# A change to a kernel

A Trainium2 kernel in raw Bass. Each change is traced through the code before it is run; then its result is given, and at the end why.

## The inputs

From the reference program:

~~~python
D_MODEL = 1024
BATCH = 1
SEQ = 256
DEPTH = 2
GRID_W = 64
CTX_LEN = 256
N_MIXERS = 4
DIFF_MIXER = 0
NA_MIXER = 1
GQA_MIXER = 2
CONV_MIXER = 3
HEAD_DIM = 64
ATTN_SCALE = HEAD_DIM ** -0.5
DIFF_HEADS = D_MODEL // (2 * HEAD_DIM)
NA_HEADS = D_MODEL // HEAD_DIM
NA_WR = 8
NA_WC = 16
NA_QC = 16
NA_KC = NA_QC + NA_WC
GQA_Q_HEADS = D_MODEL // HEAD_DIM
GQA_KV_HEADS = 4
GQA_GROUP = GQA_Q_HEADS // GQA_KV_HEADS
ROPE_THETA = 10000.0
Q_BLOCK = 128
CONV_WIDTH = 3
N_EXPERTS = 16
N_GROUPS = 4
GROUP_SIZE = N_EXPERTS // N_GROUPS
GROUP_SCORE_TOPK = 2
TOPK_GROUPS = 1
TOP_K = 2
EXPERT_FF = 512
NORM_EPS = 1e-6
NEG_INF = -1e30
kernel_name = 'hybrid_interleaved_diffusion_trunk_shared_router_moe'
_drawn_inputs = setup_inputs
def setup_inputs(seed: int = 0) -> dict:
    key = jax.random.key(seed)
    keys = iter(jax.random.split(key, 64))
    def nrm(shape, scale):
        return jax.random.normal(next(keys), shape, jnp.float32) * scale
    def gain(shape):
        return 1.0 + nrm(shape, 0.02)
    n_a, n_b, n_c, n_d = (len(range(m, DEPTH, N_MIXERS)) for m in range(N_MIXERS))
    d = D_MODEL
    fan = d ** -0.5
    return {
        'x': nrm((BATCH, SEQ, d), 1.0),
        'c': nrm((BATCH, d), 1.0),
        'ctx': nrm((BATCH, CTX_LEN, d), 1.0),
        'c_ctx': nrm((d,), 1.0),
        'ada_w': nrm((DEPTH, d, 6 * d), 0.5 * fan),
        'ada_b': nrm((DEPTH, 6 * d), 0.02),
        'norm1_g': gain((DEPTH, d)),
        'norm2_g': gain((DEPTH, d)),
        'final_norm_g': gain((d,)),
        'diff_w_qkv': nrm((n_a, d, 3 * d), fan),
        'diff_w_o': nrm((n_a, d, d), fan),
        'diff_lambda_q1': nrm((n_a, HEAD_DIM), 0.1),
        'diff_lambda_k1': nrm((n_a, HEAD_DIM), 0.1),
        'diff_lambda_q2': nrm((n_a, HEAD_DIM), 0.1),
        'diff_lambda_k2': nrm((n_a, HEAD_DIM), 0.1),
        'diff_subln_g': gain((n_a, 2 * HEAD_DIM)),
        'na_w_qkv': nrm((n_b, d, 3 * d), fan),
        'na_w_o': nrm((n_b, d, d), fan),
        'na_rpb': nrm((n_b, NA_HEADS, 2 * NA_WR - 1, 2 * NA_WC - 1), 0.1),
        'gqa_w_qkv': nrm((n_c, d, (GQA_Q_HEADS + 2 * GQA_KV_HEADS) * HEAD_DIM), fan),
        'gqa_w_o': nrm((n_c, GQA_Q_HEADS * HEAD_DIM, d), fan),
        'gqa_q_norm_g': gain((n_c, HEAD_DIM)),
        'gqa_k_norm_g': gain((n_c, HEAD_DIM)),
        'conv_w_in': nrm((n_d, d, 3 * d), fan),
        'conv_w': nrm((n_d, CONV_WIDTH, d), CONV_WIDTH ** -0.5),
        'conv_w_out': nrm((n_d, d, d), fan),
        'router_w': nrm((d, N_EXPERTS), fan),
        'router_bias': nrm((N_EXPERTS,), 0.01),
        'moe_w_gate': nrm((DEPTH, N_EXPERTS, d, EXPERT_FF), fan),
        'moe_w_up': nrm((DEPTH, N_EXPERTS, d, EXPERT_FF), fan),
        'moe_w_down': nrm((DEPTH, N_EXPERTS, EXPERT_FF, d), EXPERT_FF ** -0.5),
    }
def setup_inputs(seed=0):
    import zlib
    import numpy as np
    out = dict(_drawn_inputs(seed))
    spreads = {}
    factors = {'final_norm_g': 9.164, 'diff_subln_g': 3.757, 'na_rpb': 25.848}
    for name, (base, spread) in spreads.items():
        noise = np.random.default_rng([zlib.crc32(name.encode()), seed]).standard_normal(out[name].shape)
        drawn = base * np.exp(spread * noise) if base else spread * noise
        out[name] = jnp.asarray(drawn.astype(out[name].dtype))
    for name, factor in factors.items():
        out[name] = (out[name] * factor).astype(out[name].dtype)
    return out
~~~

## The kernel

This version passes the check below. Parts that the changes do not touch are left out, as marked.

~~~python
import math
from contextlib import ExitStack
import numpy as np
import concourse.bass as bass
from concourse import mybir
F32 = mybir.dt.float32
F32R = mybir.dt.float32r
I32 = mybir.dt.int32
ALU = mybir.AluOpType
ACT = mybir.ActivationFunctionType
X_AXIS = mybir.AxisListType.X
P = 128
D = 1024
KC = D // P
SEQ = 256
CTX = 256
LAYERS = 2
TILES = (SEQ + CTX) // P
CTX_TILES = CTX // P
# ... lines 20 to 46 left out
TILES_OF = [list(range(TILES)), list(range(CTX_TILES, TILES))]
CONST_PARTS = [("ident", P), ("mirror", P), ("before", P), ("slot", SLOTS), ("half", 1), ("block", BLK_COLS), ("sort", N_EXP), ("rev_expert", N_EXP),
# ... lines 49 to 54 left out
CONST_COLS = _at
VEC_ROWS = {"c_ctx": (0, 8), "c": (8, 16), "norm1": (16, 32), "norm2": (32, 48), "subln": (48, 49)}
N_VEC = 49
def constants():
# ... lines 59 to 63 left out
    put("ident", np.eye(P))
# ... lines 65 to 68 left out
    put("half", (p // SLOTS)[:, None] - GROUPS)
# ... lines 70 to 89 left out
def build_trunk(nc, x, c, ctx, c_ctx, ada_w, ada_b, norm1_g, norm2_g, final_norm_g, diff_w_qkv, diff_w_o,
# ... lines 91 to 93 left out
    with ExitStack() as stack:
# ... lines 95 to 107 left out
        tm_ctx = over("tm_ctx", SET_KB[0] + 40, [P, CTX_TILES, D])
# ... lines 109 to 111 left out
        tm_lat = over("tm_lat", SET_KB[1] + 8, [P, TILES - CTX_TILES, D])
# ... lines 113 to 130 left out
        cst = sb("cst", [P, CONST_COLS])
# ... lines 132 to 150 left out
        ps = stack.enter_context(nc.psum_tensor("ps", [P, 8, 512], F32))
# ... lines 152 to 155 left out
        def tm(l, t):
            if l == 0:
                return tm_all[:, t]
            return tm_ctx[:, t] if t < CTX_TILES else tm_lat[:, t - CTX_TILES]
# ... lines 160 to 164 left out
        def row(l, piece, t):
            s = int(t >= CTX_TILES)
# ... lines 167 to 196 left out
        def const(name, n=None):
            lo, hi = CONST_AT[name]
            return cst[:, lo:hi]
        ident = const("ident")
# ... lines 201 to 228 left out
        s_ht = [[sem(f"h_turned_{l}_{s}") for s in range(2)] for l in range(LAYERS)]
# ... lines 230 to 275 left out
        m_ga = [[sem(f"block_gathered_{l}_{b}") for b in range(2)] for l in range(LAYERS)]
        m_sc = [[sem(f"block_scattered_{l}_{b}") for b in range(2)] for l in range(LAYERS)]
        s_yl = [[sem(f"expert_rows_loaded_{l}_{b}") for b in range(2)] for l in range(LAYERS)]
# ... lines 279 to 294 left out
        for l in range(LAYERS):
# ... lines 296 to 305 left out
            def add_qkv(g, slot):
                last = max(n for n, (gg, _) in enumerate(jobs) if gg == g)
# ... lines 308 to 312 left out
                    add_ada(a, slot)
                add_qkv(0, 0)
                add_ada(ADA_QKV, 1)
                for g in range(1, 6):
                    add_qkv(g, 2 * (g % 2))
                    add_ada(ADA_QKV + 2 * g - 1, 1)
                    add_ada(ADA_QKV + 2 * g, 1)
                add_ada(ADA_QKV + 11, 1)
                for a, slot in enumerate((0, 1, LATE_STRIP, LATE_STRIP + 1)):
                    add_ada(ADA_ATT + a, slot)
                for j in range(2):
                    add_ada(ADA_ATT + 4 + j, LATE_STRIP + j)
                    add_wo(j)
                for a in range(ADA_ATT + 6, 2 * ADA):
                    add_ada(a, LATE_STRIP + a % 2)
            else:
                for i, g in enumerate(groups):
                    add_qkv(g, (i + 2) % 3)
                for j in range(2):
                    add_wo(j)
            strips.append(plan_l)
            at.append(index)
        def strip(l, j):
            return STRIP_AT[strips[l][j][4]]
        def before_in_slot(l, slot, j):
            return max((i for i in range(j) if strips[l][i][4] == slot), default=None)
        def expert_part(w, which):
            return expert_sets[:, which, w, :].rearrange("p (k n) -> p k n", n=D if w == 2 else STRIP)
        def gate_and_up(which, k, g):
            return (extra[:] if which == "extra" else expert_sets[:, which, 0:2])[:, :, k * STRIP + g * FG:k * STRIP + (g + 1) * FG]
        def wait_strip(eng, l, j):
            slot = strips[l][j][4]
            eng.wait_ge(s_ld[slot], 16 * sum(entry[4] == slot for entry in sum(strips[:l], []) + strips[l][:j + 1]))
        qkv_pos = []
        for l in range(LAYERS):
            gs = list(dict.fromkeys(g for g, _ in qkv_jobs[l]))
            qkv_pos.append([(gs.index(g), sum(gg == g for gg, _ in qkv_jobs[l][:n]), g not in
                             [gg for gg, _ in qkv_jobs[l][n + 1:]]) for n, (g, _) in enumerate(qkv_jobs[l])])
        HALF_STRIPS = 2 * 6
        HALF_INPUTS = [4, 4]
        def split_weights(eng, l, p, half):
            g = qkv_jobs[l][[pos[0] for pos in qkv_pos[l]].index(p)][0]
            st = at[l]["qkv", g]
            number = HALF_STRIPS * l + 2 * p + half
            high = w_high[(2 * p + half) % 3][:]
            ks = slice(half * KC // 2, (half + 1) * KC // 2)
            if eng is nc.scalar:
                wait_strip(eng, l, st)
                if half == 1 and p > 0:
                    eng.wait_ge(s_half, 6 * l + p)
                elif p > 1:
                    first = [pos[0] for pos in qkv_pos[l]].index(p - 1)
                    eng.wait_ge(s_qm[l], first)
                eng.copy(high, strip(l, st)[:, ks]).then_inc(s_whi, 1)
            else:
                eng.wait_ge(s_whi, number + 1)
                eng.tensor_tensor(w_low[:, strips[l][st][4], ks], strip(l, st)[:, ks], high,
                                  ALU.subtract).then_inc(s_wlo, 1)
        def split_inputs(eng, l, s, half):
            ks, cols = slice(half * KC // 2, (half + 1) * KC // 2), slice(s * CTX, s * CTX + (CTX, SEQ)[s])
            number = sum(HALF_INPUTS[:l]) + 2 * s + half
            if eng is nc.scalar:
                for copied in (s_heA, s_heD):
                    eng.wait_ge(copied[l], s * KC // 2 + (half + 1) * KC // 4)
                eng.copy(x_high[:, ks, cols], hT[:, ks, cols]).then_inc(s_xhi, 1)
            else:
                eng.wait_ge(s_xhi, number + 1)
                eng.tensor_tensor(x_low[:, ks, cols], hT[:, ks, cols], x_high[:, ks, cols],
                                  ALU.subtract).then_inc(s_xlo, 1)
        STREAM_BANKS = [(0, 1, 2, 3), (2, 3, 6, 7)]
        def stream_in(eng, l, s):
            for half in range(2):
                j = 2 * half + (eng is nc.vector)
                eng.wait_ge(s_ht[l][s], j + 1)
                for c in range(2):
                    k = 2 * j + c
                    src = ps[:, STREAM_BANKS[s][j], c * 2 * P:(c + 1) * 2 * P]
                    dst = hT[:, k, s * 2 * P:(s + 1) * 2 * P]
                    shift, scale = mod[:, l, k, s:s + 1], mod[:, l, KC + k, s:s + 1]
                    if eng is nc.scalar:
# ... lines 393 to 399 stand in the diff
            copies, index = [], []
            for g, t in qkv_jobs[l]:
                if l == 0 and g < 4 and t >= CTX_TILES:
                    n_dve += 1
                    copies.append(("dve", s_qeD[l], n_dve))
                else:
                    n_act += 1
                    copies.append(("act", s_qeA[l], n_act))
                index.append(n_qk if g < 4 else None)
                n_qk += g < 4
            qkv_copy.append(copies)
            qk_index.append(index)
        N_QK = [sum(i is not None for i in qk_index[l]) for l in range(LAYERS)]
        units = [[(t, h) for t in TILES_OF[0] for h in range(DIFF_HEADS)],
                 [(t, 2 * g + c) for g in range(NA_HEADS // 2) for t in TILES_OF[1] for c in range(2)]]
        HEAD_PAIRS = NA_HEADS // 2
        def row_sums(u):
            return att[:, u % 4:u % 4 + 2, 4 * (u // 4 % 2) + 2:4 * (u // 4 % 2) + 3]
        def inverse_sums(u, n=1):
            return att[:, u % 4:u % 4 + n, 4 * (u // 4 % 2) + 3:4 * (u // 4 % 2) + 4]
        def mod_banks(a):
            return (6, 7) if a < ADA_ATT else (6, 6)
        def key_tiles(t):
            return CTX_TILES if t < CTX_TILES else TILES
        NT = [len(t) for t in TILES_OF]
        HALF = D // 2
        def scaled(l, m):
            return sum(NT[:l]) + m + 1
        N_KEPT = [4, 2]
        def gate_set(p):
            return p if p < EXTRA else "extra" if p == EXTRA else (p - 1) % 3
        def nth_load(w, p):
            used = [q for q in range(N_EXP) if (q % 3 if w == 2 else gate_set(q)) == (p % 3 if w == 2 else gate_set(p))]
            return used.index(p) + 1, len(used)
        VECTOR_LOADS = 7
        LATE_LOADS = 6
        block = stack.enter_context(nc.Block())
        @block.sync
        def _(sp):
            def small(dst, src):
                sp.dma_start(dst, src).then_inc(s_small, 16)
            small(cst[:], consts)
            small(vec_rows[8:16, :], c.rearrange("a (r p) -> (a r) p", p=P))
            small(vec_rows[0:8, :], c_ctx.rearrange("(r p) -> r p", p=P))
            small(vec_rows[16:32, :], norm1_g.rearrange("l (r p) -> (l r) p", p=P))
            small(vec_rows[32:48, :], norm2_g.rearrange("l (r p) -> (l r) p", p=P))
            small(vec_rows[48:49, :], diff_subln_g)
            small(adab_rows[0:96, :], ada_b.rearrange("l (r p) -> (l r) p", p=P))
            def load_strip(l, j):
                src, g, _, _, slot = strips[l][j]
                last = before_in_slot(l, slot, j)
                if last is not None:
                    _, _, used, value, _ = strips[l][last]
                    sp.wait_ge(used, value)
                sp.dma_start(strip(l, j), src.rearrange("(k p) n -> p k n", p=P)[:, :, g * STRIP:(g + 1) * STRIP]) \
                    .then_inc(s_ld[slot], 16)
            for j in range(2):
                load_strip(0, j)
            sp.dma_start(resid[:, 0:CTX_TILES], ctx.rearrange("a (t p) d -> p (a t) d", p=P)).then_inc(s_x, 16)
            sp.dma_start(resid[:, CTX_TILES:TILES], x.rearrange("a (t p) d -> p (a t) d", p=P)).then_inc(s_x, 16)
            for j in range(2, ADA_QKV + 1):
                load_strip(0, j)
            for i, v in enumerate((diff_lambda_q1, diff_lambda_k1, diff_lambda_q2, diff_lambda_k2)):
                sp.dma_start(lam_in[:, i, :], v.broadcast_to([P, HD])).then_inc(s_late, 16)
            sp.dma_start(rbias[:], router_bias.partition_broadcast(P)).then_inc(s_late, 16)
            sp.dma_start(rw[:], router_w.rearrange("(k p) e -> p k e", p=P)).then_inc(s_late, 16)
            def load_rows(l, targets):
                for i, piece, s in targets:
                    src = bass.AP(mod_dram[l], (piece * KC * 2 + s) * P, [[0, P], [2 * P, KC], [1, P]])
                    sp.dma_start(rows[:, i].rearrange("p (k n) -> p k n", n=P), src).then_inc(s_rows, 16)
            late = at[0]["ada", ADA_ATT + 2]
            for j in range(ADA_QKV + 1, late):
                load_strip(0, j)
            sp.wait_ge(s_modR, 1)
            sp.dma_start(mod_dram[0].ap(), mod_rows[:]).then_inc(s_modD, 16)
            sp.wait_ge(s_qm[0], len(qkv_jobs[0]))
            load_strip(0, late)
            sp.wait_ge(s_modD, 16)
            sp.wait_ge(s_qt[0], N_QK[0])
            load_strip(0, late + 1)
# ... lines 480 to 569 left out
            _, n1 = load_experts(1)
# ... lines 571 to 576 left out
        def _(pool):
# ... lines 578 to 585 left out
            for l in range(LAYERS):
# ... lines 587 to 593 left out
                def gather(b, idx=None):
                    idx = gather_idx[:, b:b + 1] if idx is None else idx
# ... lines 596 to 660 left out
        def _(act):
# ... lines 662 to 687 left out
            for l in range(LAYERS):
# ... lines 689 to 697 left out
                else:
                    for m in range(CTX_TILES, TILES):
                        weigh_first(0, m)
                    for t in range(CTX_TILES, TILES):
                        act.wait_ge(s_cb[0], t + 1)
                        norm1(1, t)
                def copy_turned(m, g, t):
# ... lines 705 to 710 left out
                    q_to, t0 = (qT, t) if l == 0 else (q_lat, t - CTX_TILES)
                    act.copy(q_to[:, kk, t0 * P:(t0 + 1) * P], src).then_inc(s_qc[l], 1)
                last = None
                for n, (g, t) in enumerate(qkv_jobs[l]):
                    pos, job, is_last = qkv_pos[l][n]
                    if l == 1 and n == CTX_TILES:
# ... lines 717 to 721 left out
                    if qkv_copy[l][n][0] == "act":
                        m = qk_index[l][n]
                        act.wait_ge(s_qm[l], n + 1)
                        if m is None:
# ... lines 726 to 732 left out
                    if last is not None:
# ... lines 734 to 737 left out
                if last is not None:
# ... lines 739 to 775 left out
                else:
                    def copy_probs1(u):
# ... lines 778 to 781 left out
                        cols = slice((t - CTX_TILES) * P, (t - CTX_TILES + 1) * P)
# ... lines 783 to 865 left out
                if l == 0:
                    for half in range(2):
                        split_weights(act, 1, 0, half)
                for m in range(2):
                    weigh_first(l, m)
                if l == 0:
                    for t in range(CTX_TILES):
# ... lines 873 to 880 left out
        def _(dve):
# ... lines 882 to 940 left out
            for l in range(LAYERS):
# ... lines 942 to 950 left out
                if l == 0:
                    for half in range(2):
                        split_weights(dve, l, 0, half)
# ... lines 954 to 961 left out
                else:
                    for t in range(CTX_TILES, TILES):
                        add_experts(0, t)
                    for t in range(CTX_TILES, TILES):
                        norm1(1, t)
                for n, (g, t) in enumerate(qkv_jobs[l]):
# ... lines 968 to 973 left out
                    if l == 1 and n == CTX_TILES:
# ... lines 975 to 984 left out
                    lo = CONST_AT["cos"][0] + 32 * (t - CTX_TILES)
                    cos = cst[:, lo:lo + 32].unsqueeze(1).to_broadcast([P, 16, 32])
                    lo = CONST_AT["sin"][0] + 32 * (t - CTX_TILES)
                    sin = cst[:, lo:lo + 32].unsqueeze(1).to_broadcast([P, 16, 32])
# ... lines 989 to 1042 left out
                else:
# ... lines 1044 to 1054 left out
                    for u in range(U + 8):
                        if u < U:
                            t, h = units[1][u]
                            lo = 2 - 2 * (t - CTX_TILES)
# ... lines 1059 to 1084 left out
                def finish_row(m):
# ... lines 1086 to 1095 left out
                    stt(logit_rows[:, cols], ps[:, 6, cols], stat[:, 3, t:t + 1], logit_shift[:, int(t >= CTX_TILES)],
# ... lines 1097 to 1194 left out
                step(ts(out_of, out_of, const("half"), None, ALU.add))
# ... lines 1196 to 1201 left out
                    is_at, part_of = (t[0:1] for t in (ahead, by_expert))
                    def bcast(row, axis):
                        return row.unsqueeze(axis).to_broadcast([1, N_EXP, N_EXP])
                    step(dve.tensor_reduce(pos, is_at, X_AXIS, ALU.add))
                    step(tt(is_at, bcast(pos, 1), bcast(const("block")[0:1, 0:N_EXP], 2), ALU.is_equal))
                    step(tt(part_of, is_at, bcast(nb[0:1], 1), ALU.mult))
                    step(dve.tensor_reduce(blocks, part_of, X_AXIS, ALU.add))
                    step(tt(part_of, is_at, bcast(const("block")[0:1, 0:N_EXP], 1), ALU.mult))
                    step(dve.tensor_reduce(order, part_of, X_AXIS, ALU.add))
                    step(dve.tensor_tensor_scan(cum, blocks, blocks, 0.0, ALU.add, ALU.max))
                    step(dve.tensor_copy(plan[:, 2 + N_EXP:], order))
                half_n = rt[0:1, 8, 0:1]
                step(ts(half_n, cum[0:1, N_EXP - 1:], 0.5, 0.25, ALU.mult, ALU.add))
                step(ts(half_n, half_n, ROUND, None, ALU.add))
                step(ts(half_n, half_n, -ROUND, None, ALU.add))
                step(dve.tensor_copy(plan[:, 1:1 + N_EXP], cum[0:1]))
                sync(dve.tensor_copy(plan[:, 1 + N_EXP:2 + N_EXP], half_n), s_idx[l])
                up = ps[:, 0, FG:2 * FG]
                def turn_block_in(b):
                    dve.transpose(blk_inT, blk_in[b].rearrange("p (j k) -> p k j", k=KC)).then_inc(m_xt[l], 1)
                dve.sem_inc(m_ac[l], 1)
                dve.sem_inc(m_at[l], 1)
                dve.wait_ge(m_ga[l][0], 16)
                turn_block_in(0)
                pairs = dve.value_load(plan[0:1, N_EXP + 1:N_EXP + 2], min_val=N_EXP // 2, max_val=(MAX_BLOCKS + 1) // 2)
                with dve.Fori(0, pairs) as j:
                    for b in range(2):
                        dve.wait_ge(m_ga[l][1 - b], 16 * j + 16 + 16 * b)
                        dve.wait_ge(m_gu[l], 2 * j + b + 1)
                        turn_block_in(1 - b)
                        dve.wait_ge(m_si[l], 2 * j + b + 1)
                        dve.wait_ge(m_at[l], 2 * j + b + 1)
                        tt(blk_act, up, blk_silu, ALU.mult).then_inc(m_ac[l], 1)
                        dve.wait_ge(m_ac[l], 2 * j + b + 2)
                        dve.wait_ge(m_dn[l], 2 * j + b + 1)
                        dve.transpose(blk_actT, blk_act.rearrange("p (j k) -> p k j", k=FF // P)).then_inc(m_at[l], 1)
                if l == 0:
                    for half in range(2):
                        split_weights(dve, 1, 0, half)
                for m in range(2):
                    add_experts(l, m)
                if l == 0:
                    for t in range(CTX_TILES):
                        norm1(1, t)
            dve.wait_ge(s_sq, squares("2 of 1") + 3 * NT[1] - 1)
            dve.wait_ge(s_fg, 16)
            sync(mean_square(stat[:, 1, 0:TILES], stat[:, 0, 0:TILES], D), s_fms)
            dve.wait_ge(s_frt, 1)
            step(dve.reciprocal(stat[:, 3, 0:TILES], stat[:, 2, 0:TILES]))
            for m, t in enumerate(TILES_OF[1]):
                stt(heads_out(1, t), resid[:, t], stat[:, 3, t:t + 1], rows[:, GAIN_ROW], ALU.mult, ALU.mult).then_inc(s_fin, 1)
        @block.tensor
        def _(pe):
            def turn(dst, src, rows_n=P):
                return pe.transpose(dst, src, ident[0:rows_n, 0:rows_n])
            def turn_mirrored(dst, src):
                return pe.matmul(dst, src, const("mirror"), start=True, stop=True)
            pe.wait_ge(s_small, 16 * VECTOR_LOADS)
            turn(ps[:, 7, 0:N_VEC], vec_rows[0:N_VEC, :], N_VEC).then_inc(s_vec_t, 1)
            turn(ps[:, 7, P:P + 96], adab_rows[0:96, :], 96).then_inc(s_vec_t, 1)
            pe.wait_ge(s_cond, 2)
            pe.wait_ge(s_v, 2)
            pe.wait_ge(s_set, 1)
            def mod_products(a):
                wait_strip(pe, 0, at[0]["ada", a])
                if a >= 1:
                    pe.wait_ge(s_adc, a)
                    pe.wait_ge(s_adr, a)
                if a == ADA:
                    pe.wait_ge(s_modR, 1)
                for k in range(KC):
                    q = 32 * (k % 4)
                    mm = pe.matmul(ps[q:q + 32, mod_banks(a)[0], :], cond[:, k, :], strip(0, at[0]["ada", a])[:, k, :],
                                   start=(k < 4), stop=(k >= 4), skip_group_check=True)
                mm.then_inc(s_ada, 1)
            def mod_turn(a):
                pe.wait_ge(s_adc, a + 1)
                for k in range(4):
                    mm = turn(ps[:, mod_banks(a)[1], k * P:(k + 1) * P], mod_part[:, k * P:(k + 1) * P])
                mm.then_inc(s_adt, 1)
# ... lines 1282 to 1288 stand in the diff
                def turn_stream(s):
                    pe.wait_ge(s_xn[l], CTX_TILES * (s + 1))
                    if s == 1:
                        for copied in (s_heA, s_heD):
                            pe.wait_ge(copied[l], KC // 2)
                        if l == 0:
                            pe.wait_ge(s_adr, ADA_QKV)
                    for j, bank in enumerate(STREAM_BANKS[s]):
                        for c in range(2):
                            for t in range(2):
                                mm = turn(ps[:, bank, (2 * c + t) * P:(2 * c + t + 1) * P],
                                          tm(l, 2 * s + t)[:, (2 * j + c) * P:(2 * j + c + 1) * P])
                        mm.then_inc(s_ht[l][s], 1)
                def turn_qk(n):
                    m = qk_index[l][n]
                    _, copied, value = qkv_copy[l][n]
                    pe.wait_ge(copied, value)
                    if m >= 2:
                        pe.wait_ge(s_qc[l], m - 1)
                    mirrored = l == 1 and qkv_jobs[l][n][0] < 2
                    for k in range(4):
                        mm = (turn_mirrored if mirrored else turn)(ps[:, 4 + m % 2, k * P:(k + 1) * P],
                                  tm(l, 0)[:, (m % 2) * STRIP + k * P:(m % 2) * STRIP + (k + 1) * P])
                    mm.then_inc(s_qt[l], 1)
                for n, (g, t) in enumerate(qkv_jobs[l]):
                    if n == 0:
# ... lines 1315 to 1321 stand in the diff
                    if n >= 2:
                        kind, copied, value = qkv_copy[l][n - 2]
                        pe.wait_ge(copied, value)
                    pos, job, is_last = qkv_pos[l][n]
                    half_strip = HALF_STRIPS * l + 2 * pos
                    for k in range(KC):
                        half = k // (KC // 2)
                        if k % (KC // 2) == 0:
                            if pos == 0:
                                pe.wait_ge(s_xlo, sum(HALF_INPUTS[:l]) + 2 * (t // CTX_TILES) + half + 1)
                            if job == 0:
                                pe.wait_ge(s_wlo, half_strip + half + 1)
                        tok = slice(t * P, (t + 1) * P)
                        high = w_high[(2 * pos + half) % 3][:, k % (KC // 2), :]
                        low = w_low[:, strips[l][st][4], k, :]
                        for i, (x_part, w_part) in enumerate(((x_high, high), (x_high, low), (x_low, high))):
                            mm = pe.matmul(ps[:, n % 2], x_part[:, k, tok], w_part, start=(k == 0 and i == 0),
                                           stop=(k == KC - 1 and i == 2))
                        if k == KC // 2 - 1 and is_last:
                            mm.then_inc(s_half, 1)
                    mm.then_inc(s_qm[l], 1)
                    if n >= 1 and qk_index[l][n - 1] is not None:
                        turn_qk(n - 1)
                    if l == 0:
                        a = ADA_QKV + n // 2
                        if n == 0:
                            for copied in (s_heA, s_heD):
                                pe.wait_ge(copied[0], KC)
                        if n % 2 == 0:
                            if a == ADA:
                                modulation_rows(0)
                            mod_products(a)
                        else:
                            mod_turn(a)
                if qk_index[l][-1] is not None:
                    turn_qk(len(qkv_jobs[l]) - 1)
                pe.wait_ge(s_qc[l], N_QK[l])
                for _, copied, value in qkv_copy[l][-2:]:
                    pe.wait_ge(copied, value)
                if l == 0:
                    def scores(u):
                        t, h = units[0][u]
                        nk = key_tiles(t) * P
                        if u >= 2:
                            pe.wait_ge(s_ex[0], 2 * (u - 1))
                        for cc in range(2):
                            dims = slice(cc * HD, (cc + 1) * HD)
                            mm = pe.matmul(ps[:, 2 * (u % 2) + cc, 0:nk], qT[dims, h, t * P:(t + 1) * P],
                                           kT[dims, h, 0:nk], start=True, stop=True)
                        mm.then_inc(s_sc[0], 1)
                    def turn_probs(u):
                        t, h = units[0][u]
                        pe.wait_ge(s_pr, u + 1)
                        if u >= 2:
                            pe.wait_ge(s_pc[0], u - 1)
                        for k in range(key_tiles(t)):
                            mm = turn(ps[:, (4, 7)[u % 2], k * P:(k + 1) * P], hT[:, 2 * (u % 3), k * P:(k + 1) * P])
                        mm.then_inc(s_pt[0], 1)
                    def attend(u):
                        t, h = units[0][u]
                        nk = key_tiles(t)
                        pe.wait_ge(s_pc[0], u + 1)
                        if u >= 1:
                            pe.wait_ge(s_oe[0], u)
                        for k in range(nk):
                            mm = pe.matmul(ps[:, 5, 0:2 * HD], hT[:, 6 + u % 2, k * P:(k + 1) * P],
                                           val[:, k, h * 2 * HD:(h + 1) * 2 * HD], start=(k == 0), stop=(k == nk - 1))
                        mm.then_inc(s_pv[0], 1)
                    U = len(units[0])
                    for u in range(U + 3):
                        if u < U:
                            scores(u)
                        if u % ATT_STEP == 0 and u // ATT_STEP < 2 * ADA - ADA_ATT:
                            mod_products(ADA_ATT + u // ATT_STEP)
                        if 2 <= u < U + 2:
                            turn_probs(u - 2)
                        if u >= 3:
                            attend(u - 3)
                        if u % ATT_STEP == 1 and u // ATT_STEP < 2 * ADA - ADA_ATT:
                            a = ADA_ATT + u // ATT_STEP
# ... lines 1402 to 1404 left out
                else:
                    def scores1(pair):
                        if pair >= 4:
                            pe.wait_ge(s_ex[1], pair - 2)
                        for u in (pair, pair + 1):
                            t, h = units[1][u]
                            dims = slice(h % 2 * HD, (h % 2 + 1) * HD)
                            pe.matmul(ps[:, u % 4], q_lat[dims, h // 2, (t - CTX_TILES) * P:(t - CTX_TILES + 1) * P], kT[dims, h // 2, :],
# ... lines 1413 to 1420 left out
                    def broadcast_sums(g):
# ... lines 1422 to 1424 left out
                        for u in range(4 * g, 4 * g + 4):
                            t, h = units[1][u]
                            pe.matmul(ps[h % 2 * HD:(h % 2 + 1) * HD, 5 + g % 2, SEQ + (t - CTX_TILES) * P:SEQ + (t - CTX_TILES + 1) * P],
                                      inverse_sums(u).rearrange("p a b -> p (a b)").to_broadcast([P, HD]), ident, start=True, stop=True,
# ... lines 1429 to 1434 left out
                                mm = pe.matmul(ps[c * HD:(c + 1) * HD, 5 + g % 2, 0:SEQ], val[:, k, h * HD:(h + 1) * HD],
                                               prob_T[:, g % 2, c, k], start=(k == 0), stop=(k == TILES - 1), skip_group_check=True)
                        if keys[-1] == TILES - 1:
                            mm.then_inc(s_pv[1], 1)
                    U = len(units[1])
                    for u in range(0, U + 8, 2):
                        if u < U:
                            scores1(u)
                        if 3 <= u < U + 3:
                            turn_probs1(u - 3)
                        if u >= 8 and u % 4 == 0:
                            broadcast_sums(u // 4 - 2)
                            attend1(u // 4 - 2, (0, 1))
                        if u >= 8 and u % 4 == 2:
                            attend1(u // 4 - 2, (2, 3))
                        if 2 <= u < U + 2:
                            turn_probs1(u - 2)
                def turn_out(m):
                    t = TILES_OF[l][m]
                    pe.wait_ge(s_on, m + 1)
                    for hf in range(2):
                        if m >= 1:
                            pe.wait_ge(s_oc[l], 2 * (m - 1) + hf + 1)
                        for k in range(4):
                            mm = turn(ps[:, 4 + hf, k * P:(k + 1) * P], heads_out(l, t)[:, (4 * hf + k) * P:(4 * hf + k + 1) * P])
                        mm.then_inc(s_ot[l], 1)
                def project_out(m):
                    t = TILES_OF[l][m]
                    for hf in range(2):
                        j = 2 * m + hf
                        if j >= 2:
                            pe.wait_ge(s_we[l], j - 1)
                        if m == 0:
                            wait_strip(pe, l, at[l]["wo", hf])
                        for k in range(KC):
                            if l == 0 and hf == 0 and k % (KC // 2) == 0:
                                pe.wait_ge(s_oc[0], 2 * m + k // (KC // 2) + 1)
                            heads_T = hT[:, k, t * P:(t + 1) * P] if l == 0 else o_lat[:, k, m * P:(m + 1) * P]
                            mm = pe.matmul(ps[:, j % 2], heads_T, strip(l, at[l]["wo", hf])[:, k, :],
                                           start=(k == 0), stop=(k == KC - 1))
                            if k == KC - 1:
                                mm.then_inc(s_wm[l], 1)
                            if hf == 0 and m >= 1 and k == 1:
                                turn_row(m - 1, 1)
                            if hf == 0 and m >= 1 and k == KC - 2:
                                logits(m - 1, 1)
                            if hf == 1 and k == KC // 2:
                                turn_row(m, 0)
                def turn_row(m, hf):
                    t = TILES_OF[l][m]
                    pe.wait_ge(s_we[l], 2 * m + hf + 1)
                    if m >= 1:
                        pe.wait_ge(s_h2A[l], 2 * (m - 1) + hf + 1)
                    for k in range(4):
                        mm = turn(ps[:, 2 + hf, k * P:(k + 1) * P], resid[:, t, (4 * hf + k) * P:(4 * hf + k + 1) * P])
                    mm.then_inc(s_h2t[l], 1)
                def logits(m, hf):
                    t = TILES_OF[l][m]
                    pe.wait_ge(s_h2A[l], 2 * m + hf + 1)
                    for k in range(4 * hf, 4 * hf + 4):
                        mm = pe.matmul(ps[:, 6, m * N_EXP:(m + 1) * N_EXP], turned_row(l, m)[:, k, :],
                                       router_w2[:, int(t >= CTX_TILES), k, :], start=(k == 0), stop=(k == KC - 1))
                    if hf == 1:
                        mm.then_inc(s_lg[l], 1)
                if l == 0:
                    turn_out(0)
                else:
                    pe.wait_ge(s_oe[1], HEAD_PAIRS)
                if l == 0:
                    pe.wait_ge(s_late, 16 * LATE_LOADS)
                    pe.wait_ge(s_modR, 2)
                pe.wait_ge(s_mod, 4 + l)
                one = const("block")[:, 1:2].to_broadcast([P, P])
                for s in range(l, 2):
                    mm = pe.matmul(ps[:, 6, (TILES + s) * N_EXP:(TILES + s + 1) * N_EXP], one, logit_shift[:, s], start=True, stop=True)
                mm.then_inc(s_lg[l], 1)
                for m in range(NT[l]):
                    if l == 0 and m + 1 < NT[l]:
                        turn_out(m + 1)
                    project_out(m)
# ... lines 1515 to 1523 stand in the diff
                nt = NT[l]
                w = nt * N_EXP
                both = rt[:, 10:12, :].rearrange("p i w -> p (i w)")
                pe.matmul(ps[:, 4, 0:w + N_EXP], const("before"), both[:, 0:w + N_EXP], start=True, stop=False)
                for j in range(nt):
                    later = both[:, j * N_EXP:(j + 1) * N_EXP].unsqueeze(1).to_broadcast([P, nt - j, N_EXP])
                    mm = pe.matmul(ps[:, 4, (j + 1) * N_EXP:w + N_EXP].rearrange("p (a b) -> p a b", b=N_EXP), ones, later,
                                   start=False, stop=(j == nt - 1))
                mm.then_inc(s_rk[l], 1)
                keep_busy((9, 7)[l])
                pe.wait_ge(s_oh[l], 2)
                for q in range(2 * nt):
                    for g in range(GROUPS):
                        mm = pe.matmul(ps[g * SLOTS:(g + 1) * SLOTS, 4, P:P + BLK_COLS], oh_slot[:, q], oh_blk[:, q],
                                       start=(q == 0), stop=(q == 2 * nt - 1), skip_group_check=True)
                mm.then_inc(s_tab[l], 1)
                keep_busy((11, 10)[l])
                def block_products(bank, n_out, lhs_T, n_chunks, weights):
                    for k in range(n_chunks):
                        for g in range(GROUPS):
                            mm = pe.matmul(ps[g * SLOTS:(g + 1) * SLOTS, bank, 0:n_out], lhs_T[:, k, :], weights(k, g),
                                           start=(k == 0), stop=(k == n_chunks - 1), skip_group_check=True)
                    return mm
                def gates_ups(i, which):
                    pe.wait_ge(m_xt[l], i + 1)
                    pe.wait_ge(m_ac[l], i + 1)
                    block_products(0, 2 * FG, blk_inT, KC, lambda k, g: gate_and_up(which, k, g)).then_inc(m_gu[l], 1)
                def downs(i, which):
                    pe.wait_ge(m_at[l], i + 2)
                    pe.wait_ge(m_y[l], i + 1)
                    down = expert_part(2, which)
                    block_products(5, DG, blk_actT, FF // P, lambda k, g: down[:, k, g * DG:(g + 1) * DG]).then_inc(m_dn[l], 1)
                def gates_loaded(p, rounds=0):
                    nth, per_layer = nth_load(0, p)
                    for w in range(2):
                        pe.wait_ge(m_wl[gate_set(p)][w], 16 * (nth + rounds + l * per_layer))
                def down_loaded(p, rounds=0):
                    nth, per_layer = nth_load(2, p)
                    pe.wait_ge(m_wl[p % 3][2], 16 * (nth + rounds + l * per_layer))
                def block_end(p):
                    return pe.value_load(plan[0:1, bass.ds(p + 1, 1)], min_val=1, max_val=MAX_BLOCKS)
                def expert(p, first, end, rounds=0, then=None):
                    if p == EXTRA:
                        pe.wait_ge(s_extra, 32 * (l + 1))
                    else:
                        gates_loaded(p, rounds)
                    gates_ups(first, gate_set(p))
                    after = None if then is None else block_end(then)
                    down_loaded(p - 1, rounds)
                    downs(first - 1, (p - 1) % 3)
                    with pe.If(first + 1 < end):
                        down_loaded(p, rounds)
                        pe.sem_inc(s_turn_pe, 1)
                        with pe.Fori(first + 1, end) as i:
                            gates_ups(i, gate_set(p))
                            downs(i - 1, p % 3)
                    return after
                pe.sem_inc(m_dn[l], 1)
                gates_loaded(0)
                gates_ups(0, 0)
                pe.wait_ge(s_idx[l], 2)
                ends = [block_end(0), block_end(1)]
                with pe.If(1 < ends[0]):
                    down_loaded(0)
                    with pe.Fori(1, ends[0]) as i:
                        gates_ups(i, 0)
                        downs(i - 1, 0)
                for p in range(1, 4):
                    ends.append(expert(p, ends[p - 1], ends[p], then=p + 1 if p < 3 else None))
                with pe.Fori(0, (N_EXP - 4) // 3) as three:
                    end_0, end_1 = block_end(3 * three + 3), block_end(3 * three + 4)
                    end_2 = expert(4, end_0, end_1, three, 3 * three + 5)
                    end_3 = expert(5, end_1, end_2, three, 3 * three + 6)
                    expert(6, end_2, end_3, three)
                pairs = pe.value_load(plan[0:1, N_EXP + 1:N_EXP + 2], min_val=N_EXP // 2, max_val=(MAX_BLOCKS + 1) // 2)
                n = pe.value_load(plan[0:1, N_EXP:N_EXP + 1], min_val=N_EXP, max_val=MAX_BLOCKS)
                down_loaded(N_EXP - 1)
                downs(n - 1, 0)
                for count in (m_gu, m_dn):
                    pe.matmul(ps[0:SLOTS, 3, 0:SLOTS], ident[:, 0:SLOTS], ident[:, 0:SLOTS], start=True, stop=True) \
                        .then_inc(count[l], 1)
# ... lines 1605 to 1622 left out
~~~

## The check

Each version is built for the chip and then run in the instruction-level simulator with its race detector on. The run must end, and the outputs must be finite and agree with the reference within bounds. A version can fail by a data race, a semaphore race, a deadlock, NaN or inf, wrong values, a read of memory that it has not written, or a refusal by the build. The simulator fills memory that was never written with NaN and refuses most reads of bytes that still belong to an earlier tile.

## Change 1, to the kernel above

~~~diff
--- before.py
+++ after.py
@@ -393,7 +393,11 @@
                         eng.activation(dst, src, ACT.Identity, bias=shift, scale=scale).then_inc(s_heA[l], 1)
                     else:
                         eng.tensor_scalar(dst, src, scale, shift, ALU.mult, ALU.add).then_inc(s_heD[l], 1)
-                split_inputs(eng, l, s, half)
+                if eng is nc.scalar:
+                    split_inputs(eng, l, s, half)
+            if eng is nc.vector:
+                for half in range(2):
+                    split_inputs(eng, l, s, half)
         qkv_copy, qk_index = [], []
         for l in range(LAYERS):
             n_act = n_dve = n_qk = 0
@@ -1282,7 +1286,11 @@
             def modulation_rows(l):
                 pe.wait_ge(s_mod, l + 2)
                 turn(ps[0:96, 6, 0:P], mod[:, l].rearrange("p j s -> p (j s)")).then_inc(s_modT, 1)
+            def keep_busy(count):
+                for _ in range(count):
+                    pe.matmul(ps[:, 3, 0:2 * P], ident, cst[:, 0:2 * P], start=True, stop=True)
             for a in range(ADA_QKV):
+                keep_busy((0, 0, 8, 3)[a])
                 mod_products(a)
                 mod_turn(a)
             for l in range(LAYERS):
@@ -1315,7 +1323,7 @@
                         turn_stream(0)
                         for copied in (s_heA, s_heD):
                             pe.wait_ge(copied[l], KC // 2)
-                    if n == (0, CTX_TILES)[l]:
+                    if n == (1, CTX_TILES)[l]:
                         turn_stream(1)
                     st = at[l]["qkv", g]
                     wait_strip(pe, l, st)
@@ -1515,9 +1523,6 @@
                     logits(m, 0)
                 turn_row(NT[l] - 1, 1)
                 logits(NT[l] - 1, 1)
-                def keep_busy(count):
-                    for _ in range(count):
-                        pe.matmul(ps[:, 3, 0:2 * P], ident, cst[:, 0:2 * P], start=True, stop=True)
                 keep_busy((19, 13)[l])
                 pe.wait_ge(s_set, l + 2)
                 pe.wait_ge(s_ch[l], 1)
~~~

### Trace

1. The hunks, in order.
 - Hunk 1, `stream_in`: on the scalar engine `split_inputs` still follows each half. On the vector engine both calls move behind both halves of the stream copies. It touches PSUM banks `STREAM_BANKS[s]`, `hT`, `x_high`, `x_low` and semaphores `s_ht`, `s_heA`, `s_heD`, `s_xhi`, `s_xlo`.
 - Hunk 2: `keep_busy` is defined earlier in the tensor block and called in the first `ADA_QKV` loop with `(0, 0, 8, 3)[a]`. It writes PSUM bank 3, columns 0 to 255, and reads `ident` and `cst`.
 - Hunk 3: in layer 0 `turn_stream(1)` moves from job n = 0 to job n = 1. Layer 1 keeps n = 2 (`CTX_TILES`). It touches banks 2, 3, 6, 7 and `s_ht[0][1]`.
 - Hunk 4: the old definition of `keep_busy` is removed. Its later calls remain.

2. Hunk 1, counts. With s = 0, the vector engine takes j = 1, then j = 3, waiting `s_ht[l][0]` >= 2, then >= 4, and makes two `.then_inc(s_heD[l], 1)` for each. So `s_heD` goes 2, then 4. The scalar engine takes j = 0 and j = 2 and raises `s_heA` to 2, then 4. A full stream gives 4 on each semaphore, and both streams give 8.

3. Could the new vector order form a cycle with the scalar engine? The scalar `split_inputs` for half 0 waits `s * KC // 2 + (half + 1) * KC // 4` = 2 on both semaphores, and for half 1 it waits 4. The vector copies wait on `s_ht` alone, so they no longer sit behind `s_xhi`. The vector splits then wait `s_xhi` >= 1 and >= 2 for s = 0, which the scalar copies supply. No cycle arises. The increments of `s_xlo` still come as half 0, then half 1, matching the tensor wait `2 * (t // CTX_TILES) + half + 1`.

4. Is the vector engine's read of its own fresh `hT` safe? The Trainium skill (the VectorE page) warns that a same-engine read after write needs a semaphore. Here the scalar engine waits on `s_heD` and then raises `s_xhi`, on which the vector split waits. The chain through `s_xhi` covers chunks from both engines.

5. Hunk 2, the tuple index. Layer 0 adds strips `ADA_QKV` to `ADA_QKV + 11` beside six groups of four tiles. In the job loop `a = ADA_QKV + n // 2` covers 12 values for 24 jobs. The stream needs shift and scale, 2 x 1024 columns, which is four strips of 512. That gives `ADA_QKV` = 4, so the tuple of four is indexed by 0 to 3. The line that defines it is left out, but this count agrees with the tuple.

6. Hunk 2, bank 3 and its operands. `cst` is loaded by the first `small`, and the tensor engine has passed `pe.wait_ge(s_small, 16 * VECTOR_LOADS)`, seven loads in full. The output is 256 fp32 columns, half a bank, with `start=True, stop=True`. The products of this phase use bank 6 and the turns use bank 7 (`mod_banks`), so no printed reader is on bank 3. The next writer of bank 3 is `turn_stream(0)`, j = 3, on the same engine, and the skill's TensorE page states that matmuls start and complete in program order. Nothing printed reads bank 3 before `s_ht[0][0]` reaches 4. This closes.

7. Hunk 4, scope. `keep_busy` is now bound in the tensor function before its first call, and the calls `keep_busy((19, 13)[l])` and later ones find it there. Its body does not use `l`. This closes.

8. Hunk 3, layer 0, job n = 0. The tensor engine runs:
 - `turn_stream(0)`: banks 0, 1, 2, 3 are written and `s_ht[0][0]` reaches 4.
 - `pe.wait_ge(copied[l], KC // 2)`: `s_heA[0]` and `s_heD[0]` >= 4. Step 2 supplies 4 each from stream 0.
 - `if n == (1, CTX_TILES)[l]`: 0 == 1 is false, so stream 1 is not turned.
 - The job's products into bank 0, behind the waits on `s_xlo` and `s_wlo`. For a context tile the `s_xlo` values are 1 and 2, supplied by stream 0 as in step 3. Then `s_qm[0]` is raised to 1.
 - `n >= 1` is false, so there is no `turn_qk`.

9. Next in the same trip comes `if l == 0:` with `if n == 0: for copied in (s_heA, s_heD): pe.wait_ge(copied[0], KC)`. `KC` is `D // P` = 8. Which increments lift the count from 4 to 8? Those of `stream_in(eng, 0, 1)`: the scalar engine adds 4 to `s_heA[0]` and the vector engine adds 4 to `s_heD[0]`.

10. Can stream 1 be copied by then? Its copies stand behind `eng.wait_ge(s_ht[l][s], j + 1)` with s = 1: the scalar engine waits `s_ht[0][1]` >= 1, and the vector engine waits >= 2. The semaphore `s_ht[0][1]` is raised by `mm.then_inc(s_ht[l][s], 1)` inside `turn_stream(1)`, on the tensor engine. After the change that call stands at the top of trip n = 1, behind the wait of step 9 on the same queue.

11. Could another increment of `s_heA[0]` or `s_heD[0]` break the ring? The scalar split for s = 1, half = 1 waits 4 + 4 = 8 as the sign that stream 1 has been copied in full. That fits a total of exactly 8, with nothing extra between. Where the two engines call `stream_in` is in lines left out, but no placement helps, since the copies need `s_ht[0][1]` anyway. The version before the change ran `turn_stream(1)` earlier in trip 0, ahead of the wait for 8, so the wait was satisfiable. The diff leaves the wait of step 9 at n == 0.

12. If job 0 were a latent tile instead, its products would wait for `s_xlo` >= 3, which also needs stream 1, and the tensor engine would stop even sooner. The job order does not rescue the trip.

13. Layer 1. `turn_stream(1)` stays at n = 2, and the wait for `KC` is under `if l == 0`. Nothing changes there, and it is never reached.

14. Does a fault come before the stall? The banks used up to job 0 are 6 and 7, then 3 by the filler, then 0 to 3 by stream 0, then 0 by the job behind the wait for both counts at 4. The new vector order delays the half-0 write of `x_low`, and the products wait on `s_xlo`; it also moves the j = 3 copies ahead of that write, still behind their wait on `s_ht`. No race or unwritten read shows in these lines.

15. Weighing. Hunks 1, 2 and 4 close. Hunk 3 leaves a ring: the tensor engine waits for `s_heA[0]` and `s_heD[0]` >= 8 at the end of job 0, while the scalar and vector engines need `s_ht[0][1]`, raised only in job 1. It holds on every schedule, because it lies in the program order of one queue. The forecast is a deadlock in layer 0, with the tensor engine stuck after its first projection job.

Verdict before the run: it deadlocks (chance of passing: 2 in 100).

### Result

The version deadlocked.

~~~text
DeadlockException: Deadlock detected!
simulate(): machine quiescent with 17 timeline(s) still parked — deadlock:
  core 0 I-1314: parked on SemWait { wait: SyncWait { sync_type: semaphore, id: 132, ant_name: Some("h_turned_0_1"), wait_mode: sem_ge_imm, wait_value: Some(1), wait_reg: None }, receive_overhead_ns: 8 }
  core 0 I-2428: parked on SemWait { wait: SyncWait { sync_type: semaphore, id: 132, ant_name: Some("h_turned_0_1"), wait_mode: sem_ge_imm, wait_value: Some(2), wait_reg: None }, receive_overhead_ns: 7 }
  core 0 I-3926: parked on SemWait { wait: SyncWait { sync_type: semaphore, id: 135, ant_name: Some("h_modulated_act_0"), wait_mode: sem_ge_imm, wait_value: Some(8), wait_reg: None }, receive_overhead_ns: 12 }
[cut]
~~~

## Trying a fix

Steps 9 and 10 name the ring: `h_modulated_act_0` >= 8 against `h_turned_0_1` >= 1 and >= 2 (three of 17 parked lines; rest cut). The wait guards bank 6, so the repair moves it and strip 4's product behind stream 1, before `turn_qk(0)`.

~~~diff
--- before.py
+++ after.py
@@ -1349,17 +1349,18 @@
                             mm.then_inc(s_half, 1)
                     mm.then_inc(s_qm[l], 1)
+                    if l == 0 and n == 1:
+                        for copied in (s_heA, s_heD):
+                            pe.wait_ge(copied[0], KC)
+                        mod_products(ADA_QKV)
                     if n >= 1 and qk_index[l][n - 1] is not None:
                         turn_qk(n - 1)
                     if l == 0:
                         a = ADA_QKV + n // 2
-                        if n == 0:
-                            for copied in (s_heA, s_heD):
-                                pe.wait_ge(copied[0], KC)
-                        if n % 2 == 0:
+                        if n % 2 == 1:
+                            mod_turn(a)
+                        elif n > 0:
                             if a == ADA:
                                 modulation_rows(0)
                             mod_products(a)
-                        else:
-                            mod_turn(a)
                 if qk_index[l][-1] is not None:
                     turn_qk(len(qkv_jobs[l]) - 1)
~~~

Stream 1 is now turned before the wait for 8, so both copiers can supply it. Bank 6 is refilled only after that wait, and `mod_turn(4)` follows for bank 7. Job 1 uses bank 1, already released at count 4. Counts stay the same, and the product still precedes `turn_qk(0)`. The remaining risk is a left-out scalar or vector line that needs stream 1 before job 0; none is likely. Chance of passing: 86 in 100.

The patched version passed the check.

The run confirms that the ring is gone and that no fault which the check finds hid behind it; the patched version was not run on a chip. The patch cures the fault and keeps all four hunks, though no run tested one alone. It gives up an overlap: job 1 no longer stands between `mod_products(ADA_QKV)` and its `mod_turn`. Straight after `turn_stream(1)` was another possible place, not run. The forecast's "none is likely" guessed at left-out lines.

## Why change 1 failed

The deciding rule comes from the code: a wait cannot be met by increments that depend on a later instruction of the same queue. Before the change, `turn_stream(1)` stood ahead of the wait in the same trip, and that order protected it. A chip would hang too (not run), since the Trainium skill's page on debugging hangs names unsatisfiable semaphore waits as a cause.

The trace in hindsight. The forecast was right, and steps 8 to 10 decided it. Step 3's "no longer sit behind `s_xhi`" holds only within one call of `stream_in`: the vector copies of a later call still come after the splits of the earlier call, which wait on `s_xhi`. Step 13's "Nothing changes there" holds for hunk 3 alone, since hunk 1 reorders the vector splits of layer 1 too. Step 5 inferred `ADA_QKV` = 4 from printed counts, since its definition is left out, step 11 had no printed call site of `stream_in`, and steps 8 and 12 covered both kinds of first tile because the job order is left out; the ring needs none of these. The trace did not ask what the wait guards: `mod_products` writes bank 6, which stream 1 uses too. The patched version keeps hunks 1 to 4, so the check accepts the split vector order, the early filler on bank 3 and the later stream together.

To carry over. When a block that produces for other engines is moved later on its queue, look on that queue for every wait between the old and new place, and count whether that wait can be met without the block's increments. If it cannot, the version deadlocks: put the block back ahead of the wait, or move the wait behind the block together with the work that it guards.
